# A change to a kernel

A Trainium2 kernel in Tile. Each change is traced through the code before it is run; then its result is given, and at the end why.

## The inputs

From the reference program:

~~~python
D_MODEL = 1024
BATCH = 1
SEQ = 512
DEPTH = 2
A_HEADS = 4
A_DK = 128
A_DV = 128
A_KD = A_HEADS * A_DK
A_WIDTH = A_HEADS * A_DV
A_CHUNK = 64
B_Q_HEADS = 8
B_KV_HEADS = 2
B_HEAD_DIM = 64
B_WIDTH = B_Q_HEADS * B_HEAD_DIM
B_KV_WIDTH = B_KV_HEADS * B_HEAD_DIM
WINDOW = 128
ROPE_DIM = B_HEAD_DIM // 4
ROPE_THETA = 500000.0
AB_IN_WIDTH = 2 * A_KD + 2 * A_WIDTH + B_WIDTH + 2 * B_KV_WIDTH
AB_OUT_WIDTH = A_WIDTH + B_WIDTH
POOL_WINDOWS = (2, 4, 8, 16)
POOL_GROUPS = 4
POOL_GROUP = D_MODEL // POOL_GROUPS
D_FF = 2816
CONV_WIDTH = 3
N_EVEN = (DEPTH + 1) // 2
N_ODD = DEPTH // 2
ALPHA = (2.0 * DEPTH) ** 0.25
BETA = (8.0 * DEPTH) ** -0.25
LN_EPS = 1e-5
RMS_EPS = 1e-6
F32 = jnp.float32
CTX_LEN = 256
GRID_W = 64
N_EVEN_2 = (DEPTH + 1) // 2
N_ODD_2 = DEPTH // 2
N_MOD = 6
EPS = 1e-6
MIX_WIDTH = D_MODEL
FOURIER_WIDTH = MIX_WIDTH // 2
FOURIER_GROUPS = 4
FOURIER_GROUP_DIM = FOURIER_WIDTH // FOURIER_GROUPS
GLA_HEADS = 4
GLA_DV = GLA_VAL_WIDTH // GLA_HEADS
def setup_inputs(seed=0):
    out = dict(first_inputs(seed))
    for name, value in second_inputs(seed + 1).items():
        if name != "x":
            out[name + "_2"] = value
    return out
def setup_inputs(seed=0):
    import zlib
    import numpy as np
    out = dict(_drawn_inputs(seed))
    spreads = {}
    factors = {'hgrn_norm_g': 8.0,
     'attn_sinks': 8.0,
     'pool_scale': 8.0,
     'ffn_conv_b': 8.0,
     'g_norm_mix_2': 3.739,
     'g_norm_ffn_2': 3.175,
     'g_norm_final_2': 2.723,
     'g_gla_out_2': 7.183,
     'g_q_2': 8.0,
     'g_k_2': 8.0,
     'b_ffn_conv_2': 3.739}
    for name, (base, spread) in spreads.items():
        noise = np.random.default_rng([zlib.crc32(name.encode()), seed]).standard_normal(out[name].shape)
        drawn = base * np.exp(spread * noise) if base else spread * noise
        out[name] = __import__('jax').numpy.asarray(drawn.astype(out[name].dtype))
    for name, factor in factors.items():
        out[name] = (out[name] * factor).astype(out[name].dtype)
    return out
~~~

## The kernel

This version passes the check below. Parts that the changes do not touch are left out, as marked.

~~~python
from itertools import chain
from contextlib import ExitStack, contextmanager
import numpy as np
import concourse.bass as bass
import concourse.bacc as bacc
import concourse.tile as tile
from concourse import mybir
F32 = mybir.dt.float32
F32R = mybir.dt.float32r
I32 = mybir.dt.int32
U8 = mybir.dt.uint8
AF = mybir.ActivationFunctionType
ALU = mybir.AluOpType
PSUM = bass.MemoryType.PSUM
P = 128
D = 1024
KD = 8
T = 512
TC = 256
# ... lines 20 to 41 left out
    for pair in range(2):
# ... lines 43 to 46 left out
def constants():
# ... lines 48 to 51 left out
    up = []
    for b in LEVELS:
        pair = (s // (2 * b)) == (t // (2 * b))
# ... lines 55 to 84 left out
    for pair in range(2):
# ... lines 86 to 101 left out
def layout(inp):
# ... lines 103 to 140 left out
    a["g_q"] = vec_layout(g("g_q_2"))[:, 0].copy()
    a["g_k"] = vec_layout(g("g_k_2"))[:, 0].copy()
# ... lines 143 to 150 left out
DEBUG = dict(h0a=(128,8,512),oa=(128,4,512),ob=(128,4,512),h0b=(128,8,512),h1b=(128,8,512))
MARKS = []
NRAW = 3
# ... lines 154 to 160 stand in the diff
    def __init__(self, tc, A):
        self.tc = tc
        self.nc = tc.nc
        self.A = A
        self.n = 0
    def nm(self, s):
        self.n += 1
        return f"{s}_{self.n}"
    def pool(self, es, name, bufs=1, **kw):
        return es.enter_context(self.tc.tile_pool(name=name, bufs=bufs, **kw))
    def t(self, pool, shape, tag, dt=F32, bufs=None):
        kw = {} if bufs is None else {"bufs": bufs}
        return pool.tile(shape, dt, tag=tag, name=self.nm(tag), **kw)
    def ps(self, shape=(P, 512), tag=None):
        if tag is None:
            i = self.turn[self.banks] = self.turn.get(self.banks, -1) + 1
            tag = self.banks[i % len(self.banks)]
        return self.psum.tile(list(shape), F32, tag=tag, bufs=NPS[tag], name=self.nm(tag))
    def mm(self, out, l, r, start, stop, **kw):
        self.last = self.nc.tensor.matmul(out, l, r, start=start, stop=stop, **kw)
        return self.last
# ... lines 182 to 187 left out
    def mark(self, s):
        MARKS.append((int(self.nc.get_next_instruction_name().split("-")[1]), s))
# ... lines 190 to 202 left out
    def setup(self, es):
        nc = self.nc
        self.cp = self.pool(es, "cp")
        self.wp = self.pool(es, "wp")
        self.xp = self.pool(es, "xp")
        self.np = self.pool(es, "np")
        self.psum = self.pool(es, "psum", 1, space=PSUM)
        self.bn = None
        self.turn = {}
        self.banks, self.temp = "abcdef", "nt"
        self.fillers, self.credit, self.gate_ins, self.dmas = [], 0, None, []
        for name, w, v in (("ones", P, 1.0), ("onesD", P, 1.0 / D), ("colD", 1, 1.0 / D), ("col128", 1, 1.0 / P),
                           ("mhalf", 4, -0.5)):
# ... lines 216 to 233 stand in the diff
        self.not_before(self.nc.sync.dma_start(t, src))
        return t
    def not_before(self, dma):
        if self.gate_ins is not None:
            self.tc.add_manual_dep(dma.ins, self.gate_ins.ins.name, NOSYNC, reason="not before")
        return dma
    def slot(self):
        return [self.t(self.wp, [P, 1024], x, F32R, bufs=NW) for x in ("wh", "wl")]
    def half(self, src, nk=KD):
        r = self.raw(src, nk * P)
# ... lines 244 to 246 left out
    def wide(self, src):
# ... lines 248 to 257 left out
    def cvec(self, name):
        cv = self.load(name)
# ... lines 260 to 262 left out
    def mod(self, M, cv, w, bias, i, cols=1, width=1024, bufs=2):
        nc = self.nc
        pool = self.mp
        nu = width // 512
        for o in range(0, D, width):
# ... lines 268 to 282 left out
            for j in range(cols):
                ps = self.ps((P, nu * P), "ss")
                ins = None
                for q in range(4):
                    y = self.mm(ps[32 * q:32 * q + 32, :], self.ones[:, 0:32], accs[j][:, q * nu * P:(q + 1) * nu * P],
                                True, True, skip_group_check=True, tile_position=(0, 32 * q))
                    if ins is not None:
                        self.tc.add_manual_dep(y.ins, ins.ins.name, NOSYNC, reason="side by side")
                    ins = y
                row = self.t(self.np, [P, 2, P], "row")[:, :nu]
                nc.scalar.copy(row, ps.rearrange("p (u c) -> p u c", c=P))
                tp = self.ps((P, nu, P), "ss")
                for u in range(nu):
                    nc.tensor.transpose(tp[:, u, :], row[:, u, :], self.ident)
# ... lines 297 to 303 stand in the diff
            c = next(self.fillers[0], None)
            if c is None:
                self.fillers.pop(0)
            else:
                self.credit -= c
# ... lines 309 to 314 stand in the diff
        nc = self.nc
        b = self.ps((P, nch * P), "ss")
        for c in range(0, nch, 2):
            dg = self.t(self.np, [P, 2, P], "dg", bufs=3)
# ... lines 319 to 321 left out
            self.mm(b[:, c * P:(c + 2) * P], self.ones, dg.rearrange("p c q -> p (c q)"), True, True)
        return b
    def power(self, col, nch):
        r = self.t(self.np, [P, 4], "rc", bufs=2)[:, :nch]
        self.nc.gpsimd.tensor_tensor(out=r, in0=col, in1=self.mhalf[:, :nch], op=ALU.pow)
# ... lines 327 to 334 left out
    def feat_rstd(self, sq, n):
        nch = n // P
# ... lines 337 to 341 left out
    def norm_pool(self):
        with self.tc.tile_pool(name=self.nm("bn"), bufs=1, reuse_waits="tile") as p:
            old, self.bn = self.bn, p
            yield
            self.bn = old
    def norm(self, kind, X, c0, n=256):
        return dict(kind=kind, X=X, c0=c0, n=n, s=None, q=None)
    def shift(self, X, c0, n=256, pe=False):
        nc = self.nc
        x = lambda k: X[:, k, c0:c0 + n]
        with self.tc.tile_pool(name=self.nm("shift"), bufs=1, reuse_waits="tile") as p:
# ... lines 353 to 366 left out
        X, c0, n = st["X"], st["c0"], st["n"]
# ... lines 368 to 380 left out
    def norm_end(self, st):
        nc = self.nc
        X, c0, n = st["X"], st["c0"], st["n"]
        nch = n // P
        cc = self.t(self.np, [P, 4], "cc", bufs=2)
        if st["kind"] == "rms":
            o = self.token_sums([st["q"]], self.colD)
            c = cc[:, :nch]
            nc.vector.tensor_scalar(out=c, in0=o[:, 0], scalar1=EPS, scalar2=None, op0=ALU.add)
            return self.spread(self.power(c, nch), nch)
        o = self.token_sums([st["s"], st["q"]], self.colD)
        m, c = cc[:, :nch], cc[:, 2:2 + nch]
        nc.vector.tensor_copy(m, o[:, 0])
        mb = self.spread(m, nch)
        nc.vector.tensor_tensor(out=c, in0=m, in1=m, op=ALU.mult)
        nc.vector.scalar_tensor_tensor(out=c, in0=o[:, 1], scalar=LN_EPS, in1=c, op0=ALU.add, op1=ALU.subtract)
        rb = self.spread(self.power(c, nch), nch)
        for k in range(KD):
            x = X[:, k, c0:c0 + n]
            nc.vector.tensor_tensor(out=x, in0=x, in1=mb, op=ALU.subtract)
        return rb
    def apply(self, out, X, c0, n, A, B, rs):
        for k in range(KD):
            self.apply1(out, X, k, c0, n, A, B, rs)
# ... lines 405 to 417 left out
    def split(self, oh, ol, src):
        self.nc.scalar.copy(oh, src)
        self.nc.vector.tensor_tensor(out=ol, in0=src, in1=oh.bitcast(F32), op=ALU.subtract)
    def ln_residual(self, X, c0, n, A, B, rs, fast=False):
        nc = self.nc
        if not fast:
            rc = self.t(self.bn, [P, 256], "rs", bufs=2)[:, :n]
            nc.scalar.copy(rc, rs)
        for k in range(KD):
            x = X[:, k, c0:c0 + n]
            if fast:
                nc.vector.scalar_tensor_tensor(out=x, in0=x, scalar=A[:, k:k + 1], in1=rs, op0=ALU.mult, op1=ALU.mult)
                nc.scalar.activation(x, x, AF.Identity, bias=B[:, k:k + 1])
            else:
# ... lines 432 to 439 stand in the diff
    def projT(self, w, h, c0=0, n=T, nk=KD):
        ps = self.ps((P, n))
        self.proj(ps, w, [x[:, :, c0:c0 + n] for x in h], nk)
        return ps
    def projN(self, src, hs, put):
        ws = self.wide(src)
        for c, hl in enumerate(hs):
# ... lines 447 to 449 left out
                    self.mm3(o, [x[:, 4 * j + k, :] for x in hl], [x[:, k, :] for x in ws[j]],
                             j == 0 and k == 0, j == 1 and k == 3)
            put(c, o)
# ... lines 453 to 459 stand in the diff
            for c0 in range(0, n, nh):
                st[c0] = self.norm(kind, X, c0)
            for d in range(KD):
                w = self.half(src[d])
                if d < 6:
                    ps = self.ps((P, n))
                    for k in range(KD):
                        self.mm3(ps, [x[:, k, :] for x in w], cat(k), k == 0, k == KD - 1)
                    self.add_out(X, d, 0, n, ps, gv)
                    for c0 in range(0, n, nh):
# ... lines 470 to 475 stand in the diff
                    for k in range(KD):
                        self.mm3(ps, [x[:, k, :] for x in w], [x[:, c0:c0 + nh] for x in cat(k)], k == 0, k == KD - 1)
# ... lines 478 to 491 stand in the diff
            def up_group(f0, f1, first):
                g = (self.t(gp, [P, gmax, tot], "gH", F32R, bufs=2), self.t(gp, [P, gmax, tot], "gL", F32R, bufs=2))
                f = f0
                if first:
                    nf2 = 2
                    n0 = segs[0][3]
                    ws, pss = [], []
                    for i in range(nf2):
                        ws.append([self.half(up[f0 + i, j]) for j in range(2)])
                        pss.append([self.ps((P, n0)) for _ in range(2)])
                    for c0 in range(0, n0, 256):
                        for i in range(nf2):
                            for j in range(2):
                                self.proj(pss[i][j][:, c0:c0 + 256], ws[i][j], [x[:, :, c0:c0 + 256] for x in segs[0][0]])
# ... lines 506 to 531 left out
            def last_down(gs):
# ... lines 533 to 545 left out
                for h, X, gv, n in segs:
                    nh = min(n, 256)
                    for c0 in range(0, n, nh):
                        st[id(X)][c0] = self.norm(kind, X, c0)
                        for d in range(KD):
# ... lines 551 to 554 left out
                            self.add_out(X, d, c0, nh, ps, gv)
# ... lines 556 to 559 left out
            for i, (f0, f1) in enumerate(groups):
                g = up_group(f0, f1, i == 0)
                if i == 0 and kind == "ln":
                    for c0 in (0, 256):
                        self.shift(segs[0][1], c0)
                if prev and i < len(groups) - nlast + 1:
                    down_group(*prev.pop())
# ... lines 567 to 572 stand in the diff
        nc = self.nc
        cw, cb = self.cw1, self.cb1
        def gate(gp, f, pu, pv, n):
            t = self.t(gp, [P, T], "t", bufs=2)[:, :n]
            nc.scalar.activation(t, pu, AF.Identity, scale=cw[:, l, 2, f:f + 1], bias=cb[:, l, f:f + 1])
            for j, sh in ((1, 1), (0, 2)):
                nc.vector.scalar_tensor_tensor(out=t[:, sh:], in0=pu[:, :n - sh], scalar=cw[:, l, j, f:f + 1],
                                               in1=t[:, sh:], op0=ALU.mult, op1=ALU.add)
            nc.scalar.activation(t, t, AF.Silu)
            nc.vector.tensor_tensor(out=t, in0=t, in1=pv, op=ALU.mult)
            return t
        return gate
    def gate2(self, l):
# ... lines 586 to 593 left out
        def gate(gp, f, pg, pv, n):
            t = self.t(gp, [P, T], "t", bufs=2)[:, :n]
            u = self.t(gp, [P, T], "u", bufs=2)[:, :n]
# ... lines 597 to 601 left out
        return gate
    def head_out(self, y, o, g, sil, n):
        nc = self.nc
        sq = self.nt(n)
        nc.scalar.activation(sq, o, AF.Square)
# ... lines 607 to 614 stand in the diff
        pi = self.t(self.tmp, [P, T], self.temp, I32, bufs=NT[self.temp])
        nc.sync.dma_start(pi, self.A["pos"].rearrange("(o t) -> o t", o=1).broadcast_to([P, T]))
        a, k = self.nt(), self.nt()
# ... lines 618 to 621 left out
        nc.vector.tensor_scalar(out=k, in0=k, scalar1=magic, scalar2=None, op0=ALU.add)
        nc.vector.tensor_scalar(out=k, in0=k, scalar1=-magic, scalar2=None, op0=ALU.add)
# ... lines 624 to 636 left out
    def lower_bounds(self):
# ... lines 638 to 645 left out
        nc.vector.tensor_scalar(out=om, in0=lb, scalar1=-1.0, scalar2=1.0, op0=ALU.mult, op1=ALU.add)
        return lb, om
    def even1(self, h, X, gv, kind, st, extra):
        nc = self.nc
        A = self.A
        win = A["w_in"]
        sl = lambda j: slice(j * T, (j + 1) * T)
# ... lines 653 to 659 stand in the diff
            self.nsinks = self.t(ep, [P, 8], "nsinks")
            nc.sync.dma_start(self.nsinks, A["sinks"].broadcast_to([P, 8]))
            nc.vector.tensor_scalar(out=self.nsinks, in0=self.nsinks, scalar1=-1.0, scalar2=None, op0=ALU.mult)
            v = self.t(ep, [P, 4, T], "v")
            sag = self.t(ep, [P, 4, T], "sag")
            lb, om = self.lb, self.om
            PI, kk, q = [[self.t(ep, [P, T], f"{x}{i}") for i in range(4)] for x in ("PI", "kk", "q")]
            es2 = es.enter_context(ExitStack())
            cp = self.pool(es2, "hgrnc", reuse_waits="tile")
            sp = self.pool(es2, "swa", reuse_waits="tile")
            qr = self.t(sp, [P, 4, T], "qr")
            kp = [[self.t(sp, [P, T], f"kp{a}{b}") for b in range(2)] for a in range(2)]
            vd = self.t(sp, [P, 4, 2, 2, 64], "vd")
            done = set()
            cat = []
# ... lines 675 to 684 left out
            def values(j):
                self.projN(win[8 + 2 * j:10 + 2 * j], hs, lambda c, ps: nc.scalar.copy(v[:, c, j * 256:(j + 1) * 256], ps))
            def projections():
                with ExitStack() as es3:
                    rp = self.pool(es3, "rope", reuse_waits="tile")
                    for hd in (1, 2, 3):
                        if hd == 2:
                            values(1)
                            yield
                        yield from gates(hd)
                        done.add(hd)
                        yield
                    yield from self.swa_inputs(h, rp, qr, kp, vd)
                cat.extend([self.cat_tile("hH", T), self.cat_tile("hL", T)])
                self.mark("swaC")
                yield from self.swa(self.pool(es2, "swas", reuse_waits="tile"), qr, kp, vd, cat[1])
            def heads():
                for hd in range(4):
                    while hd not in done:
                        yield
                    self.mark("hgrnC")
                    yield from self.hgrn_head(cp, hd, PI[hd], kk[hd], q[hd], v, sag[:, hd, :])
            for _ in gates(0):
                pass
            for c0 in (0, 256):
                self.shift(X, c0)
# ... lines 711 to 717 stand in the diff
            self.dump("oa", cat[0][0].bitcast(F32))
            self.dump("ob", cat[1][0].bitcast(F32))
            self.mark("out1")
            ct = lambda k: [x[:, k % 4, :] for x in cat[k // 4]]
            yield from self.outproj(A["w_out"], ct, X, gv, T, kind, st)
    def hgrn_head(self, cp, hd, PI, kk, q, v, sil):
        nc = self.nc
        n = T
        att = self.t(cp, [P, 4, P], "att")
        SE = self.t(cp, [P, n], "SE")
        Qs = [self.t(cp, [P, n], f"lvQ{i}") for i in range(2)]
        Ks = [self.t(cp, [P, n], f"lvK{i}") for i in range(2)]
# ... lines 730 to 820 left out
    def swa(self, sp, qr, kp, vd, catB):
        nc = self.nc
        def weights(blk, g):
            lo = 0 if blk else P
            gs = slice(g * 4, g * 4 + 4)
            nm, rsum, es = [self.t(sp, [P, 8], x, bufs=3)[:, gs] for x in ("nm", "rsum", "es")]
# ... lines 827 to 845 left out
        def values(blk, g, Ps):
            nk = 2 if blk else 1
            pts = []
            for b in range(2 - nk, 2):
                tp = self.ps((P, 4, P))
                for i in range(4):
                    nc.tensor.transpose(tp[:, i, :], Ps[:, i, b * P:(b + 1) * P], self.ident)
                pt = self.nt()
                nc.scalar.copy(pt, tp.rearrange("p a q -> p (a q)"))
                pts.append((blk - 1 + b, pt))
            op = self.ps((P, 4, P))
            for n_, (kb, pt) in enumerate(pts):
                self.mm(op, vd[:, kb, g].rearrange("p a d -> p (a d)"), pt, n_ == 0, n_ == nk - 1)
            for b in range(2):
                ix = (slice(64 * b, 64 * b + 64), slice(2 * g, 2 * g + 2), slice(blk * P, (blk + 1) * P))
                self.split(catB[0][ix], catB[1][ix], op[64 * b:64 * b + 64, b::2, :])
# ... lines 862 to 871 left out
    def first_block(self, X):
        nc = self.nc
        A = self.A
        cv = self.cvec("cv1")
        m1b = self.load("mod1b")
        M = [self.t(self.cp, [P, 1, 48], f"M1_{l}") for l in range(2)]
        mod = lambda l, i, **kw: self.mod(M[l], cv, A["mod1"][l], m1b[:, l], i, 1, **kw)
# ... lines 879 to 884 left out
        with ExitStack() as es0:
            self.mp = self.pool(es0, "mp0", reuse_waits="tile")
# ... lines 887 to 919 left out
        self.mp = self.pool(es0, "mp1", reuse_waits="tile")
        st = {}
        vec = None
        for c0 in self.even1(h, X, m(0, 2), "ln", st, chain(*[mod(0, i, width=512) for i in range(2, 6)])):
            if c0 == 0:
                self.mark("ln0a")
                vec = scaled(0, 0, m(0, 4), m(0, 3))
                h = self.hpair()
            self.ln_mid(h, X, c0, vec, st)
# ... lines 929 to 938 stand in the diff
        for _, c0 in self.ffn(A["up1_0"], A["dn1_0"], [(h, X, m(0, 5), T)], groups, self.gate1(0), "ln", st, 1, *RATES[0]):
            rss.append(self.norm_end(st[id(X)][c0]))
        self.mark("pool")
# ... lines 942 to 945 left out
        st = {c0: self.norm("ln", X, c0) for c0 in (0, 256)}
        with ExitStack() as es:
            es.enter_context(self.norm_pool())
            tp = self.pool(es, "pm", reuse_waits="tile")
# ... lines 950 to 970 left out
            def windows(c0):
                for d in range(KD):
# ... lines 973 to 976 left out
                    for i in range(2):
                        o = i * P
                        first = c + i == 0
                        self.mm(ps[:, o:o + P], zd(c + i), band[:, g, 0 if first else 1, 0:P], True, first)
                        if not first:
                            self.mm(ps[:, o:o + 16], zd(c + i - 1), band[:, g, 1, P:], False, True)
# ... lines 983 to 987 left out
            self.mark("ln1a")
            h = self.hpair()
            self.ln_mid(h, X, 0, vec, st)
            windows(256)
            self.ln_mid(h, X, 256, vec, st)
# ... lines 993 to 1001 stand in the diff
        self.apply(h, X, c0, 256, a, b, rs)
        self.ln_residual(X, c0, 256, ga, ba, rs)
    def rms(self, h, X, c0, A, B, st=None, n=256):
        if st is None:
            st = {c0: self.norm("rms", X, c0)}
            for d in range(KD):
# ... lines 1008 to 1021 stand in the diff
            zH, zL = [x.rearrange("p (k c) -> p k c", c=P) for x in self.slot()]
            nc.gpsimd.memset(zH.bitcast(I32), 0)
# ... lines 1024 to 1026 left out
            nc.scalar.copy(zT, self.projT((zH, zL), h, 0, n))
            q = self.t(gp, [P, 2, n], "q")
            k_ = self.t(gp, [P, 2, n], "k")
            v = self.t(gp, [P, nch, 512], "v")
            sr = self.t(gp, [P, 4, n], "sr")
            pq = [self.t(gp, [P, nch, 2, 2, 64], f"pq{i}") for i in range(2)]
            pz = self.t(gp, [P, nch, P], "pz")
            nc.gpsimd.memset(pz, 0.0)
            cat, fin, done = [], [], set()
# ... lines 1036 to 1038 left out
            def values(j):
                self.projN(win[8 + 2 * j:10 + 2 * j], hs, lambda c, ps: nc.scalar.copy(v[:, c, j * 256:(j + 1) * 256], ps))
                done.add(j)
            def others():
# ... lines 1043 to 1047 left out
                values(1)
                yield
                for g in range(4):
                    pair = g // 2
                    u = self.nt(n)
                    nc.scalar.copy(u, self.projT(self.half(win[g]), h, 0, n))
                    yield
                    ps = self.ps((P, nch, P))
                    for c in range(nch):
                        self.mm(ps[:, c, :], u[:, c * P:(c + 1) * P], self.fd[:, pair, :], True, True)
                    nc.scalar.copy(pq[pair][:, :, :, g % 2, :], ps.rearrange("p c (i m) -> p c i m", i=2))
                    o = 64 + 32 * pair
                    row = 64 * (g % 2) + 32 * pair
# ... lines 1061 to 1080 stand in the diff
                    sb = self.nt(hn)
                    nc.scalar.copy(sb, odd)
                    nc.vector.tensor_tensor(out=ab[0], in0=even, in1=sb, op=ALU.subtract)
                    nc.vector.tensor_tensor(out=ab[1], in0=even, in1=sb, op=ALU.add)
                    for i in range(2):
                        mirrored(2 * pair + i, slice(0, P), ab[i], ab[1 - i], n)
                        yield
                    for r in (32 * pair, 64 + 32 * pair):
                        mirrored(2 * pair + 1, slice(r, r + 1), st64, st64, n)
                    yield
            def mirrored(j, rows, first, second, n):
                hn = n // 2 + 1
                oh, ol = [x[rows, j, :] for x in cat[0]]
                self.split(oh[:, :hn], ol[:, :hn], first[rows, :hn])
                self.split(oh[:, hn:], ol[:, hn:], second[rows, hn - 2:0:-1])
            def heads():
                with ExitStack() as es2:
                    gl = self.pool(es2, self.nm("gla"), reuse_waits="tile")
                    for pr in range(2):
                        while pr not in done:
                            yield
                        self.mark(f"glaC{n}")
# ... lines 1103 to 1118 stand in the diff
        nch = n // P
        tt = nc.vector.tensor_tensor
        ch = lambda x: x.rearrange("p (c t) -> p c t", t=P)
# ... lines 1122 to 1124 left out
        for d in range(2):
            ps = self.ps((P, n))
            self.mm(ps, self.wgate[:, d, pr * P:(pr + 1) * P], zT, True, True)
            b = self.b_gate[:, d, pr:pr + 1]
            e, a = self.nt(n), self.nt(n)
# ... lines 1130 to 1182 left out
        Ss, fin = [], []
        for d in range(2):
# ... lines 1185 to 1205 left out
            for i, c in enumerate(order):
# ... lines 1207 to 1215 left out
                for hh in range(2):
                    s_ = slice(64 * hh, 64 * hh + 64)
                    src = ps[s_, hh * P:(hh + 1) * P]
# ... lines 1219 to 1241 left out
    def qk(self, dst, ps, g, n, C=None, S=None):
# ... lines 1243 to 1246 left out
        nc.scalar.activation(x, ps, AF.Identity, scale=g)
        rs = self.feat_rstd(sq, n)
        if C is None:
            nc.vector.tensor_tensor(out=dst, in0=x, in1=rs, op=ALU.mult)
            return
        y = self.nt(n)
        nc.vector.tensor_tensor(out=x, in0=x, in1=rs, op=ALU.mult)
# ... lines 1254 to 1256 left out
        nc.vector.tensor_tensor(out=dst, in0=x, in1=y, op=ALU.add)
    def attention(self, h, hc, X, gv, st):
        nc = self.nc
        wq = self.A["w_qkv"]
        NK = TC + T
        sc = float(P) ** -0.5
# ... lines 1263 to 1269 stand in the diff
            q = self.t(ap, [P, 8, T], "q")
            es2 = es.enter_context(ExitStack())
            sp = self.pool(es2, "attn_s", reuse_waits="tile")
            C, S = [x.rearrange("p k t -> p (k t)")[:, :T] for x in self.ctx_tiles()[:2]]
# ... lines 1274 to 1277 left out
            def query(hd):
                self.qk(q[:, hd, :], self.projT(self.half(wq[hd]), h), self.g_q, T, C, S)
                done.add(hd)
            def queries():
                for hd in range(1, 8):
                    query(hd)
                    yield
            def scores():
# ... lines 1286 to 1312 left out
            def values():
                for hd in range(8):
                    while hd not in weights:
                        yield
                    Ps = weights[hd]
                    op = self.ps(tag="ss")
                    for kb in range(6):
                        tp = self.ps((P, 4, P))
                        for b in range(4):
                            nc.tensor.transpose(tp[:, b, :], Ps[b][:, kb * P:(kb + 1) * P], self.ident)
                        pt = self.nt()
                        nc.scalar.copy(pt, tp.rearrange("p b q -> p (b q)"))
                        self.mm(op, v[:, kb, hd // 4 * P:(hd // 4 + 1) * P], pt, kb == 0, kb == 5)
                        if kb % 2:
                            yield
                    nc.scalar.copy(q[:, hd, :], op)
            for j in range(2):
                w = self.half(wq[8 + j])
                self.qk(kT[:, j, TC:], self.projT(w, h), self.g_k, T, C, S)
# ... lines 1332 to 1338 stand in the diff
                self.split(cat[0][:, hd, :], cat[1][:, hd, :], q[:, hd, :])
            self.mark("ao")
            yield from self.outproj(self.A["w_ao"], lambda k: [x[:, k, :] for x in cat], X, gv, T, "rms", st)
# ... lines 1342 to 1348 stand in the diff
            setattr(self, n.removeprefix("k_"), self.load(n))
        self.bmask = self.load_mask("k_bmask")
        self.wgate = self.t(self.cp, [P, 2, 256], "wgate")
        nc.vector.memset(self.wgate, 0.0)
        nc.sync.dma_start(self.wgate[0:16], A["w_gate"])
        m2b = self.load("mod2b")
        cv = self.cvec("cv2")
# ... lines 1356 to 1382 stand in the diff
        with self.norm_pool():
            for c0 in (0, 256):
                self.rms(h, X, c0, ax, m(0, 0, 0))
# ... lines 1386 to 1392 stand in the diff
            self.rms(h, X, c0, ax, m(0, 0, 3), st)
        with ExitStack() as es:
# ... lines 1395 to 1401 stand in the diff
            h2 = hc2 = None
            for Xs, c0 in self.ffn(A["up2_0"], A["dn2_0"], [(h, X, m(0, 0, 5), T), (hc, Xc, m(0, 1, 5), TC)], gr,
                                   self.gate2(0), "rms", st, 1, *RATES[2]):
                if Xs is X:
                    if h2 is None:
                        ax = av(self.g_mix[:, 1], 1, 0, 1)
                        ac = av(self.g_mix[:, 1], 1, 1, 1)
                        h2 = self.hpair()
                    self.rms(h2, X, c0, ax, m(1, 0, 0), st[id(X)])
                else:
                    hc2 = (self.t(p, [P, KD, TC], "hcH", F32R), self.t(p, [P, KD, TC], "hcL", F32R))
                    self.rms(hc2, Xc, 0, ac, m(1, 1, 0), st[id(Xc)])
# ... lines 1414 to 1422 left out
        st = {id(X): {}}
        self.mark("ffn2_1")
        for _, c0 in self.ffn(A["up2_1"], A["dn2_1"], [(h, X, m(1, 0, 5), T)], [(0, 6), (6, 12), (12, 18), (18, 22)],
                              self.gate2(1), "rms", st):
            self.mark("nf")
            rs = self.norm_end(st[id(X)][c0])
# ... lines 1429 to 1438 left out
        X = k.t(k.xp, [P, KD, T], "X")
        k.cp0 = k.cp
        k.cp = k.pool(es, "cp1")
        k.es = es
        k.first_block(X)
        k.second_block(X)
def kernel(**inputs):
# ... lines 1446 to 1448 left out
    A = {n: nc.dram_tensor(n, a.shape, mybir.dt.from_np(a.dtype), kind="ExternalInput").ap() for n, a in arrays.items()}
    A["out"] = nc.dram_tensor("out", (P, KD, T), F32, kind="ExternalOutput").ap()
# ... lines 1451 to 1455 left out
~~~

## The check

Each version is built for the chip and then run in the instruction-level simulator with its race detector on. The run must end, and the outputs must be finite and agree with the reference within bounds. A version can fail by a data race, a semaphore race, a deadlock, NaN or inf, wrong values, a read of memory that it has not written, or a refusal by the build. The simulator fills memory that was never written with NaN and refuses most reads of bytes that still belong to an earlier tile. Tile gives a tile its slot at its first write; tiles of one tag take their slots in the order in which the code first writes them, while other ready work may be reordered; a deadlock over slots is found when the kernel is built. The race detector takes semaphore waits and drains, with what follows from them, as order. Queue order serves between TensorE's matmuls and transposes, except in the row-tile case below; on another engine it does not order a compute instruction's write after an earlier compute instruction's read, whatever the distance. It also counts as data races, when nothing orders them, two engines on one PSUM bank and 32-partition quadrant, reads included; two matmuls from different row tiles of one tiling mode into one bank and quadrant; and two Pool instructions in which different Q7 cores both read or both write the same 16 partitions, the cores being counted from each operand's start partition. A wait on an engine's compute instruction covers its earlier compute instructions. Most reads of SBUF or PSUM bytes last written under another tensor's name are refused, padding included.

## Change 1, to the kernel above

~~~diff
--- before.py
+++ after.py
@@ -154,7 +154,8 @@
 NW = 4
 NT = dict(nt=3, nu=4)
 NEX = 2
-RATES = ((4.2, 10), (3.5, 6), (3.5, 0))
+RATES = ((5.2, 2, "abcdef"), (6, 1, "abcd"), (3.5, 0, "abcdef"))
+SIDE = "ef"
 NPS = dict(a=1, b=1, c=1, d=1, e=1, f=1, ss=2)
 NOSYNC = mybir.DependencyInfo(mybir.DependencyClass.NoSync, mybir.DependencyReason.DATA)
 class K:
@@ -216,18 +217,20 @@
             t = self.t(self.cp, [P, w], name)
             nc.vector.memset(t, v)
             setattr(self, name, t)
-    def nt(self, n=512):
-        return self.t(self.tmp, [P, 512], self.temp, bufs=NT[self.temp])[:, :n]
+    def nt(self, n=T):
+        return self.t(self.tmp, [P, self.nt_size], self.temp, bufs=NT[self.temp])[:, :n]
     def weave(self, *threads):
         live = list(threads)
         old = self.banks, self.temp
         while live:
             for th in list(live):
-                gen, self.banks, self.temp, k = th
+                gen, banks, temp, k = th
                 for _ in range(k):
+                    self.banks, self.temp = banks, temp
                     if next(gen, self) is self:
                         live.remove(th)
                         break
+                    yield 1
         self.banks, self.temp = old
     def raw(self, src, n=1024):
         t = self.t(self.wp, [P, 1024], "raw", bufs=NRAW)[:, :n]
@@ -297,7 +300,12 @@
                 nc.vector.tensor_tensor(out=vw(M[:, j, sl]), in0=tp[:, :, ::32].rearrange("p u q -> p q u"),
                                         in1=vw(bias[:, sl]), op=ALU.add)
             yield cols
+    def in_pool(self, gens):
+        with self.tc.tile_pool(name=self.nm("mp"), bufs=1, reuse_waits="tile") as self.mp:
+            for g in gens:
+                yield from g
     def tick(self, budget, left, ins):
+        banks, self.banks = self.banks, SIDE
         self.gate_ins = ins
         self.credit += budget
         while len(self.fillers) > left and self.credit > 0:
@@ -309,6 +317,7 @@
         self.gate_ins = None
         if len(self.fillers) <= left:
             self.credit = 0
+        self.banks = banks
     def v(self, tag, n=KD):
         return self.t(self.cp, [P, n], self.nm("v" + tag))
     def spread(self, col, nch):
@@ -432,8 +441,8 @@
                 nc.gpsimd.tensor_tensor(out=x, in0=x, in1=rc, op=ALU.mult)
                 nc.gpsimd.tensor_scalar(out=x, in0=x, scalar1=A[:, k:k + 1], scalar2=B[:, k:k + 1], op0=ALU.mult,
                                         op1=ALU.add)
-    def hpair(self, n=T):
-        return (self.t(self.xp, [P, KD, n], "hH", F32R), self.t(self.xp, [P, KD, n], "hL", F32R))
+    def hpair(self, n=T, pool=None):
+        return tuple(self.t(pool or self.xp, [P, KD, n], x, F32R) for x in ("hH", "hL"))
     def proj(self, ps, w, h, nk=KD):
         for k in range(nk):
             self.mm3(ps, [x[:, k, :] for x in w], [x(k) if callable(x) else x[:, k, :] for x in h], k == 0, k == nk - 1)
@@ -453,7 +462,7 @@
     def add_out(self, X, d, c0, n, ps, gv):
         x = X[:, d, c0:c0 + n]
         self.nc.vector.scalar_tensor_tensor(out=x, in0=ps, scalar=gv[:, d:d + 1], in1=x, op0=ALU.mult, op1=ALU.add)
-    def outproj(self, src, cat, X, gv, n, kind, st):
+    def outproj(self, src, cat, X, gv, n, kind, st, side=False):
         with self.norm_pool():
             nh = 256
             todo = []
@@ -470,6 +479,8 @@
                         self.norm_add(st[c0], d)
                 else:
                     todo.append((d, w))
+                if side:
+                    yield None
             for c0 in range(0, n, nh):
                 for d, w in todo:
                     ps = self.ps((P, nh))
@@ -478,14 +489,13 @@
                     self.add_out(X, d, c0, nh, ps, gv)
                     self.norm_add(st[c0], d)
                 yield c0
-    def ffn(self, up, dn, segs, groups, gate, kind, st, nlast=1, rate=0, left=0):
+    def ffn(self, up, dn, segs, groups, gate, kind, st, nlast=1, rate=0, left=0, banks="abcdef"):
         nc = self.nc
         tot = sum(s[3] for s in segs)
         gmax = max(b - a for a, b in groups)
         with ExitStack() as es:
             gp = self.pool(es, self.nm("ffn"), reuse_waits="tile")
-            if self.fillers:
-                self.mp = self.pool(es, self.nm("mp"), reuse_waits="tile")
+            old, self.banks = self.banks, banks
             def finish(f, g, f0, o, n, pu, pv):
                 t = gate(gp, f, pu, pv, n)
                 self.split(g[0][:, f - f0, o:o + n], g[1][:, f - f0, o:o + n], t)
@@ -567,6 +577,7 @@
                 prev.append((f0, f1, g))
             while len(self.fillers) > left:
                 self.tick(1, left, self.last)
+            self.banks = old
             with self.norm_pool():
                 yield from last_down(prev)
     def gate1(self, l):
@@ -607,8 +618,8 @@
         rs = self.feat_rstd(sq, n)
         nc.vector.scalar_tensor_tensor(out=y, in0=sil, scalar=g, in1=rs, op0=ALU.mult, op1=ALU.mult)
         nc.vector.tensor_tensor(out=y, in0=y, in1=o, op=ALU.mult)
-    def cat_tile(self, tag, n):
-        t = self.t(self.xp, [P, 2, 4, n], tag, F32R)
+    def cat_tile(self, tag, n, pool=None):
+        t = self.t(pool or self.xp, [P, 2, 4, n], tag, F32R)
         return t[:, 0], t[:, 1]
     def rope_tables(self, C, S):
         nc = self.nc
@@ -653,7 +664,7 @@
         hs = [[x[:, :, c * P:(c + 1) * P] for x in h] for c in range(4)]
         with ExitStack() as es:
             self.mark("hgrnP")
-            self.tmp = self.pool(es, "tmp", reuse_waits="tile")
+            self.tmp, self.nt_size = self.pool(es, "tmp", reuse_waits="tile"), T
             ep = self.pool(es, "hgrn", reuse_waits="tile")
             for n in ("k_swmask", "k_invf", "k_sgn", "k_perm", "hg_g"):
                 setattr(self, n.removeprefix("k_"), self.load(n, pool=ep))
@@ -711,7 +722,8 @@
             values(0)
             self.mask = self.load_mask("k_mask", ep)
             done.add(0)
-            self.weave((projections(), "abc", "nt", 1), (heads(), "def", "nu", 3), (extra, "abc", "nt", NEX))
+            for _ in self.weave((projections(), "abc", "nt", 1), (heads(), "def", "nu", 3), (extra, "abc", "nt", NEX)):
+                pass
             for hd in range(4):
                 self.split(cat[0][0][:, hd, :], cat[0][1][:, hd, :], q[hd])
             es2.close()
@@ -929,10 +941,10 @@
         es0.close()
         self.gate_ins = None
         groups = [(0, 6), (6, 12), (12, 18), (18, 22)]
+        groups2 = [(i, i + 3) for i in range(0, 18, 3)] + [(18, 20), (20, 22)]
         self.dump("h0b", h[0].bitcast(F32))
         self.cp = self.pool(self.es, "cp2", reuse_waits="tile")
-        self.fillers += [mod(1, i) for i in range(6)]
-        self.second_setup()
+        self.second_setup([mod(1, i) for i in range(6)])
         st = {id(X): {}}
         self.mark("ffn1_0")
         rss = []
@@ -993,9 +1005,9 @@
         self.dump("h1b", h[0].bitcast(F32))
         self.mark("ffn1_1")
         st = {id(X): {}}
-        for _, c0 in self.ffn(A["up1_1"], A["dn1_1"], [(h, X, m(1, 5), T)], groups, self.gate1(1), "ln", st, 1, *RATES[1]):
+        for _, c0 in self.ffn(A["up1_1"], A["dn1_1"], [(h, X, m(1, 5), T)], groups2, self.gate1(1), "ln", st, 2, *RATES[1]):
             rs = self.norm_end(st[id(X)][c0])
-            self.ln_residual(X, c0, 256, self.ln_g[:, 1, 1], self.ln_b[:, 1, 1], rs)
+            self.ln_residual(X, c0, 256, self.ln_g[:, 1, 1], self.ln_b[:, 1, 1], rs, True)
     def ln_mid(self, h, X, c0, vec, st):
         a, b, ga, ba = vec
         rs = self.norm_end(st[c0])
@@ -1008,14 +1020,14 @@
                 self.norm_add(st[c0], d)
         rs = self.norm_end(st[c0])
         self.apply(h, X, c0, n, A, B, rs)
-    def even2(self, h, X, gv, n, states, last, kind, st):
+    def even2(self, h, hp, X, gv, n, states, last, kind, st, banks, side=False):
         nc = self.nc
         nch = n // P
         win = self.A["w_ei"]
         hs = [[x[:, :, c * P:(c + 1) * P] for x in h] for c in range(nch)]
         with ExitStack() as es:
             self.mark(f"e2P{n}")
-            self.tmp = self.pool(es, self.nm("tmp"), reuse_waits="tile")
+            self.tmp, self.nt_size = self.pool(es, self.nm("tmp"), reuse_waits="tile"), n
             gp = self.pool(es, self.nm("even2"), reuse_waits="tile")
             zr = self.t(gp, [P, KD, 16], "zr")
             nc.sync.dma_start(zr, self.A["w_ez"])
@@ -1061,20 +1073,30 @@
                     nc.vector.tensor_copy(pz[:, :, row], ps[:, :, o])
                     nc.gpsimd.memset(pq[pair][:, :, 1, g % 2, 32 * pair:32 * pair + 1], 0.0)
                     yield
-                cat.extend([self.cat_tile("hL", n), self.cat_tile("hH", n)])
+                cat.extend([self.cat_tile("hL", n, hp), self.cat_tile("hH", n, hp)])
                 self.mark(f"four{n}")
                 hn = n // 2 + 1
                 st64 = self.t(gp, [P, hn], "e64")
                 for pair in range(2):
-                    even, odd = self.ps((P, hn)), self.ps((P, hn))
-                    e64 = self.ps((P, hn)) if pair == 0 else None
-                    for c in range(nch):
-                        ft = self.four_tab(n, c)
-                        for i, o in enumerate((even, odd)):
-                            self.mm(o, pq[pair][:, c, i].rearrange("p g m -> p (g m)"), ft[:, i, :], c == 0, c == nch - 1)
-                        if pair == 0:
-                            self.mm(e64, pz[:, c, :], ft[:, 0, :], c == 0, c == nch - 1)
+                    stats = [pq[pair][:, :, i].rearrange("p c g m -> p c (g m)") for i in range(2)] + [pz]
+                    tabs = (0, 1, 0)
+                    no = 3 - pair
+                    if 3 * hn <= T:
+                        one = self.ps((P, 3, hn))
+                        even, odd, e64 = outs = [one[:, i] for i in range(3)]
+                        ft = self.four_tab(n, 0, nch)
+                        for i in range(no):
+                            for c in range(nch):
+                                self.mm(outs[i], stats[i][:, c], ft[:, tabs[i], c, :], c == 0, c == nch - 1)
                         yield
+                    else:
+                        even, odd, *e64 = outs = [self.ps((P, hn)) for i in range(no)]
+                        e64 = e64 and e64[0]
+                        for c in range(nch):
+                            ft = self.four_tab(n, c, 1)
+                            for i in range(no):
+                                self.mm(outs[i], stats[i][:, c], ft[:, tabs[i], 0, :], c == 0, c == nch - 1)
+                            yield
                     if pair == 0:
                         nc.scalar.copy(st64, e64)
                     ab = [self.nt(hn) for _ in range(2)]
@@ -1103,16 +1125,19 @@
                         yield from self.gla_pair(gl, pr, q[:, pr, :], k_[:, pr, :], v, zT, sr, n, states, last, fin)
             keys(0)
             values(0)
-            self.weave((others(), "abc", "nt", 1), (heads(), "def", "nu", 2))
+            for c in self.weave((others(), banks[0], "nt", 1), (heads(), banks[1], "nu", 2)):
+                if side:
+                    yield c
             for hd in range(4):
                 self.split(cat[1][0][:, hd, :], cat[1][1][:, hd, :], sr[:, hd, :])
             self.mark(f"eo{n}")
             ct = lambda k: [x[:, k % 4, :] for x in cat[k // 4]]
-            for c0 in self.outproj(self.A["w_eo"], ct, X, gv, n, kind, st):
-                yield c0, fin
-    def four_tab(self, n, c):
-        t = self.t(self.wp, [P, 1024], "raw", bufs=NRAW)[:, :n + 2].rearrange("p (i t) -> p i t", i=2)
-        self.nc.sync.dma_start(t, self.A[f"k_ft{n}"][:, :, c, :])
+            for c0 in self.outproj(self.A["w_eo"], ct, X, gv, n, kind, st, side):
+                yield 1 if c0 is None else (c0, fin)
+    def four_tab(self, n, c, k):
+        hn = n // 2 + 1
+        t = self.t(self.wp, [P, 1024], "raw", bufs=NRAW)[:, :2 * k * hn].rearrange("p (i c t) -> p i c t", i=2, c=k)
+        self.not_before(self.nc.sync.dma_start(t, self.A[f"k_ft{n}"][:, :, c:c + k, :]))
         return t
     def gla_pair(self, gp, pr, q, k_, v, zT, sr, n, states, last, fins):
         nc = self.nc
@@ -1263,7 +1288,7 @@
         hs = [[x[:, :, c * P:(c + 1) * P] for x in y] for y, n in ((hc, 2), (h, 4)) for c in range(n)]
         with ExitStack() as es:
             self.mark("attnP")
-            self.tmp = self.pool(es, "tmp_a", reuse_waits="tile")
+            self.tmp, self.nt_size = self.pool(es, "tmp_a", reuse_waits="tile"), T
             ap = self.pool(es, "attn", reuse_waits="tile")
             kT = self.t(ap, [P, 2, NK], "kT")
             v = self.t(ap, [P, 6, 256], "v")
@@ -1332,7 +1357,8 @@
                 self.qk(kT[:, j, :TC], self.projT(w, hc, 0, TC), self.g_k, TC)
             query(0)
             self.projN(wq[10:12], hs, lambda c, ps: nc.scalar.copy(v[:, c, :], ps))
-            self.weave((queries(), "ab", "nt", 1), (scores(), "cd", "nu", 4), (values(), "ef", "nu", 3))
+            for _ in self.weave((queries(), "ab", "nt", 1), (scores(), "cd", "nu", 4), (values(), "ef", "nu", 3)):
+                pass
             es2.close()
             cat = self.hpair()
             for hd in range(8):
@@ -1342,7 +1368,7 @@
     def ctx_tiles(self):
         t = self.t(self.cp, [P, KD, TC], "Xc")
         return t[:, 0:2], t[:, 2:4], t
-    def second_setup(self):
+    def second_setup(self, mods):
         nc = self.nc
         A = self.A
         for n in ("k_fd", "cw2", "cb2", "g_mix", "g_ffn", "g_fin", "b_gate", "g_gla", "g_q", "g_k"):
@@ -1356,27 +1382,36 @@
         self.M2 = [self.t(self.cp, [P, 2, 48], f"M2_{l}") for l in range(2)]
         self.Xc = self.ctx_tiles()[2]
         nc.sync.dma_start(self.Xc, A["ctxT"])
-        self.fillers += [self.mod(self.M2[l], cv, A["mod2"][l], m2b[:, l], i, 1 if l and i > 1 else 2)
-                         for l in range(2) for i in range(6)]
+        mod = lambda l, i: self.mod(self.M2[l], cv, A["mod2"][l], m2b[:, l], i, 1 if l and i > 1 else 2)
+        self.fillers += [self.in_pool(mods + [mod(0, i) for i in (1, 0, 2)]),
+                         chain(self.context(), self.in_pool([mod(0, i) for i in (3, 4, 5)])),
+                         self.in_pool([mod(1, i) for i in range(6)])]
+    def av(self, g, l, c, i):
+        o = self.v("A2")
+        self.nc.vector.scalar_tensor_tensor(out=o, in0=self.m2(l, c, i), scalar=1.0, in1=g, op0=ALU.add, op1=ALU.mult)
+        return o
+    def m2(self, l, c, i):
+        return self.M2[l][:, c, i * KD:(i + 1) * KD]
+    def context(self):
+        with ExitStack() as es:
+            self.mark("ctxn")
+            hp = self.pool(es, "hcx", reuse_waits="tile")
+            hc = self.hpair(TC, hp)
+            with self.norm_pool():
+                self.rms(hc, self.Xc, 0, self.av(self.g_mix[:, 0], 0, 1, 1), self.m2(0, 1, 0))
+            yield 1
+            stc = {}
+            for x in self.even2(hc, hp, self.Xc, self.m2(0, 1, 2), TC, None, False, "rms", stc, ("e", "f"), True):
+                if x == 1:
+                    yield 1
+                else:
+                    self.states = x[1]
+                    self.rsc = self.t(self.cp, [P, TC], "rsc")
+                    self.nc.scalar.copy(self.rsc, self.norm_end(stc[0]))
     def second_block(self, X):
         nc = self.nc
         A = self.A
-        M = self.M2
-        Xc = self.Xc
-        m = lambda l, c, i: M[l][:, c, i * KD:(i + 1) * KD]
-        def av(g, l, c, i):
-            o = self.v("A2")
-            nc.vector.scalar_tensor_tensor(out=o, in0=m(l, c, i), scalar=1.0, in1=g, op0=ALU.add, op1=ALU.mult)
-            return o
-        self.mark("ctxn")
-        hc = self.hpair(TC)
-        with self.norm_pool():
-            self.rms(hc, Xc, 0, av(self.g_mix[:, 0], 0, 1, 1), m(0, 1, 0))
-        stc = {}
-        for c0, fin in self.even2(hc, Xc, m(0, 1, 2), TC, None, False, "rms", stc):
-            states = fin
-            rsc = self.t(self.cp, [P, TC], "rsc")
-            nc.scalar.copy(rsc, self.norm_end(stc[0]))
+        Xc, m, av = self.Xc, self.m2, self.av
         self.mark("n20")
         h = self.hpair()
         ax = av(self.g_mix[:, 0], 0, 0, 1)
@@ -1386,7 +1421,7 @@
         st = {}
         ax = av(self.g_ffn[:, 0], 0, 0, 4)
         ac = av(self.g_ffn[:, 0], 0, 1, 4)
-        for c0, _ in self.even2(h, X, m(0, 0, 2), T, states, True, "rms", st):
+        for c0, _ in self.even2(h, None, X, m(0, 0, 2), T, self.states, True, "rms", st, ("abc", "def")):
             if c0 == 0:
                 self.mark("n21")
                 h = self.hpair()
@@ -1395,7 +1430,7 @@
             p = self.pool(es, "hcf", reuse_waits="tile")
             hc = (self.t(p, [P, KD, TC], "hcH", F32R), self.t(p, [P, KD, TC], "hcL", F32R))
             with self.norm_pool():
-                self.apply(hc, Xc, 0, TC, ac, m(0, 1, 3), rsc)
+                self.apply(hc, Xc, 0, TC, ac, m(0, 1, 3), self.rsc)
             gr = [(0, 2), (2, 4)] + [(i, i + 3) for i in range(4, 22, 3)]
             st = {id(X): {}, id(Xc): {}}
             self.mark("ffn2_0")
~~~

### Trace

1. Hunks in order.
- `RATES` gains a bank string and `SIDE = "ef"` appears.
- `nt` takes its width from `nt_size`. `weave` becomes a generator that sets banks and temp before every step.
- `in_pool` opens an "mp" pool around a list of mods. `tick` runs fillers under `SIDE`.
- `hpair` and `cat_tile` take a pool. `outproj` may yield None after each d.
- `ffn` sets its own banks and restores them before `last_down`.
- ffn1_1 takes `groups2`, nlast 2 and the fast residual.
- `even2` takes `hp`, `banks` and `side`. The Fourier sums share one bank at n=256, and `four_tab` loads k chunks.
- The mods and `context()` become three fillers, and `second_block` reads `self.states` and `self.rsc`.

2. `RATES` against the signature. `nlast=1, rate=0, left=0, banks=...` receives `1, *RATES[0]` = 1, 5.2, 2, "abcdef". ffn1_1 gets 2, 6, 1, "abcd", and ffn2_0 gets 1, 3.5, 0, "abcdef". Three fillers exist, so ffn1_0 drains the first, ffn1_1 the second and ffn2_0 the third. `while len(self.fillers) > left` stops before the next generator starts, so no filler pool is left open at the end of an `ffn`.

3. Who writes the modulation before it is read? Filler 1 holds mods(1,0..5) and M2[0] parts 1, 0, 2. `context` reads `m2(0,1,1)`, `m2(0,1,0)` and `m2(0,1,2)`, all written. Filler 2 adds parts 3, 4, 5 for `second_block`. Filler 3 writes M2[1], and ffn2_0 drains it before its first yield reaches `m(1,0,0)`. Generators start lazily, so `pool = self.mp` sees the pool that `in_pool` opened.

4. Could a yielded value of None pop a live filler? `outproj` yields None, but `even2` turns it into 1: `yield 1 if c0 is None else (c0, fin)`. `weave` yields 1 and `context` yields 1. `mod` yields cols. The tuple never equals 1. None reaches `tick` only at exhaustion.

5. State shared with the main thread. Between yields the filler leaves `self.temp`, `self.tmp`, `nt_size` and `self.bn` changed. The main `ffn` uses `gp` tiles in `gate1`, `shift` opens its own pool, and `norm_pool` in `ffn` comes only after the draining loop. Banks are saved and restored by `tick`, and `weave` sets its own each step. At its end `weave` restores `old`, taken under `SIDE`, so `outproj` in the context uses "ef". Pools nest: `shift` opens and closes with no tick between, and filler pools close before `gp`.

6. Main banks. The first group of ffn1_1 takes 2 x 2 = 4 tiles of [P, 512], exactly a, b, c, d. They are read before later ones are needed, as far as the printed lines show. `last_down` runs with "abcdef", and the two spreads of the "ln" `norm_end` take tag "ss", which has two slots, so they have separate banks. The context's `norm_end` is "rms", with one spread.

7. Thread `others` on bank "e" alone. Would two live tiles of one slot lock up? `projT` and `projN` make one tile and copy it. The Fourier part at n=256 has hn=129, 3 x 129 = 387 <= 512, so `one` is a single tile of 1548 bytes. Sum 0 runs c=0,1, then sum 1, then sum 2. Each start clears bits of the whole bank, not data; by the Trainium skill's PSUM page a cleared bit matters only to a group still accumulating, and the previous group is finished. With pair 1, no=2; the third region is unwritten, and `if pair == 0` guards its reader. At n=512, 3 x 257 = 771 takes the else branch: three tiles on "abc", then two.

8. Two engines on bank `one`: ScalarE copies e64 and odd, VectorE reads even. Reads collide too, per the PSUM page. They belong to one tile, and Tile serialises any same-bank pair of engines within a tensor. VectorE has one PSUM input, `even`, with `sb` in SBUF. The nt tiles ab, ab, sb are three, and nt has three.

9. `four_tab`: at n=256, 2 x 2 x 129 = 516 <= 1024, and the view `p (i c t)` matches `[:, :, c:c+k, :]`. At n=512 it is 2 x 257 = 514. The matmuls index `ft[:, tabs[i], c, :]` at n=256 and `ft[:, tabs[i], 0, :]` at n=512, where tabs (0, 1, 0) give cosine, sine, cosine as before. The raw tile is read before the yield. Its new NoSync edge points to an earlier matmul, so it makes no cycle with the data dependencies alone.

10. Thread `heads` on bank "f" alone. Does `gla_pair` hold two tiles at once? Its gate product is one tile. `head_out` reads `o` after `feat_rstd`, and `spread` there takes "ss". If `o` were a PSUM tile of "f" and the body of `feat_rstd` took another of "f", the build would deadlock. The lines that make `o` (1219 to 1241) and the body of `feat_rstd` are left out, so this stays open. The Fourier rewrite to one tile was needed for the same restriction on "e", yet that decides nothing about "f".

11. `nt_size` = 256 in the context. Printed calls there use `nt(n)` and `nt(hn)`, with 129 and 256 fitting. A bare `nt()` in the hidden GLA lines would slice 512 columns out of 256; none is printed.

12. Weight slots. `todo` keeps w for d=6 and 7 across side yields, so two of four wh/wl slots stay taken while the main thread runs. An up pair needs two more, and slots come from a free pool. The first group's four slots are wanted early, long before the context's `outproj`. `down_group` is hidden but keeps to halves in the style of its neighbours; a cycle is not shown.

13. `groups2` has 8 entries with nlast 2. `i < 7` runs the down step at i=1..6, leaving the last two groups in `prev`, and gH/gL have bufs=2. (0,3) to (15,18), (18,20), (20,22) cover 0..21 once. `last_down` is hidden for two groups, though it takes a list.

14. Fast residual: x is multiplied by A and by rs in PSUM, one PSUM input, then Identity adds B. The mean is already subtracted in `norm_end`, so the values equal the slow form.

15. Lifetimes. "hcx" holds hH and hL of 8 KiB each. The cat tiles have the same tags and size and come after the last projection of hc in `others`; `heads` reads only q, k, v and sr. `self.rsc` lives in cp. The states already outlived the context's `even2` before. Main h stays in xp, which the context no longer touches.

16. Space. ffn1_1's g tiles shrink from 4 x 12 to 4 x 6 KiB, while the context adds about 16 + 7 + 20 KiB plus the GLA pool. The total cannot be formed.

17. Weighing. No printed line fails. The riskiest new access is the shared tile `one`, closed by the outer `for i in range(no)` loop that finishes each sum before the next. What remains is the single bank "f" in hidden GLA code, a possible slot deadlock, then space. The forecast is that the version passes.

Verdict before the run: it passes the check (chance of passing: 66 in 100).

### Result

The version passed the check.

## Why change 1 passed

A near version deadlocked:

~~~text
DeadlockException: Deadlock detected!
Tile Xc_3357_18962 (needed by I-18963, InstDMACopy from kernel.py::1288) is waiting for a slot of tag 'Xc' of pool 'cp2' (bufs=1); all of that tag's slots are held by Xc_652_3079.
Tile e_1684_9022 (needed by I-9027, InstMatmult from kernel.py::181) is waiting for a slot of tag 'e' of pool 'psum' (bufs=1); all of that tag's slots are held by e_1683_9021.
Tile raw_1743_9291 (needed by I-9292, InstDMACopy from kernel.py::1129) is waiting for a slot of tag 'raw' of pool 'wp' (bufs=3); all of that tag's slots are held by raw_1686_9024, raw_1696_9054, raw_1742_9287.
[cut]
~~~

From that version to this one (the hunks that bear on the fault; one other is left out):

~~~diff
--- before.py
+++ after.py
@@ -1079,13 +1079,23 @@
                 st64 = self.t(gp, [P, hn], "e64")
                 for pair in range(2):
-                    even, odd = self.ps((P, hn)), self.ps((P, hn))
-                    e64 = self.ps((P, hn)) if pair == 0 else None
-                    for c in range(nch):
-                        ft = self.four_tab(n, c)
-                        for i, o in enumerate((even, odd)):
-                            self.mm(o, pq[pair][:, c, i].rearrange("p g m -> p (g m)"), ft[:, i, :], c == 0, c == nch - 1)
-                        if pair == 0:
-                            self.mm(e64, pz[:, c, :], ft[:, 0, :], c == 0, c == nch - 1)
+                    stats = [pq[pair][:, :, i].rearrange("p c g m -> p c (g m)") for i in range(2)] + [pz]
+                    tabs = (0, 1, 0)
+                    no = 3 - pair
+                    if 3 * hn <= T:
+                        one = self.ps((P, 3, hn))
+                        even, odd, e64 = outs = [one[:, i] for i in range(3)]
+                        ft = self.four_tab(n, 0, nch)
+                        for i in range(no):
+                            for c in range(nch):
+                                self.mm(outs[i], stats[i][:, c], ft[:, tabs[i], c, :], c == 0, c == nch - 1)
                         yield
+                    else:
+                        even, odd, *e64 = outs = [self.ps((P, hn)) for i in range(no)]
+                        e64 = e64 and e64[0]
+                        for c in range(nch):
+                            ft = self.four_tab(n, c, 1)
+                            for i in range(no):
+                                self.mm(outs[i], stats[i][:, c], ft[:, tabs[i], 0, :], c == 0, c == nch - 1)
+                            yield
                     if pair == 0:
                         nc.scalar.copy(st64, e64)
@@ -1125,7 +1135,8 @@
             for c0 in self.outproj(self.A["w_eo"], ct, X, gv, n, kind, st, side):
                 yield 1 if c0 is None else (c0, fin)
-    def four_tab(self, n, c):
-        t = self.t(self.wp, [P, 1024], "raw", bufs=NRAW)[:, :n + 2].rearrange("p (i t) -> p i t", i=2)
-        self.nc.sync.dma_start(t, self.A[f"k_ft{n}"][:, :, c, :])
+    def four_tab(self, n, c, k):
+        hn = n // 2 + 1
+        t = self.t(self.wp, [P, 1024], "raw", bufs=NRAW)[:, :2 * k * hn].rearrange("p (i c t) -> p i c t", i=2, c=k)
+        self.not_before(self.nc.sync.dma_start(t, self.A[f"k_ft{n}"][:, :, c:c + k, :]))
         return t
     def gla_pair(self, gp, pr, q, k_, v, zT, sr, n, states, last, fins):
~~~

The context's `even2` now runs as a filler with banks ("e", "f"), and `NPS` gives tag `e` one slot. The near version still made `even, odd = self.ps((P, hn)), self.ps((P, hn))` and then `e64` in the thread on "e": three live tiles for one slot. The first matmul into `odd` needs the slot that `even` holds, and `even` is released only after its readers, which also take `sb`, the copy of `odd`. The message shows this: `e_1684_9022`, needed by an `InstMatmult`, waits while `e_1683_9021`, the tile numbered just before it, holds the slot. The `raw` and `Xc` lines are likely consequences: loads and tiles queued behind the blocked matmul.

In this version `if 3 * hn <= T` holds for n=256 (hn=129, 387 columns), so `one = self.ps((P, 3, hn))` puts all three sums into one tile of 1548 bytes. With a start at `c == 0` in each sum, sharing a bank then requires that no group be open when another starts. The PSUM page states that a `first_mm` matmul clears the bits of its bank in the quadrants written. `for i in range(no)` stands outside `for c in range(nch)`, so each sum is finished first. `four_tab(n, 0, nch)` loads both chunks in one `raw` tile to allow that order. In the passing kernel "abc" gave the three tiles separate banks.

On a chip. No chip run of this version is shown, and a pass in the simulator leaves that open.

The trace in hindsight. The forecast was right. Step 7 decided it: one tile for "e", 387 columns, sums finished one at a time; step 8 covers its readers and step 9 its table load. Step 15 is false in one detail: `heads` does not read only q, k, v and sr, because it also passes `zT` to `gla_pair`, which uses it in the gate matmul. This is harmless for the lifetimes, since `zT` is a separate tile and not part of hc.

Step 10 left open whether `gla_pair` and `head_out` hold two tiles of "f"; the build's success settles that no slot deadlock arises there. Step 12's worry over `wh`/`wl` slots and step 16's unformed space total are settled the same way. Steps 6, 10, 11, 12, 13 and 15 leaned partly on left-out lines or a guess.

To carry over. When a thread's PSUM banks are cut to one single-slot tag, count the tiles it holds live at once; if they are merged into one bank, check that each accumulation group ends before the next one in the same quadrants sets `first_mm`.
